# A change to a kernel

A Trainium2 kernel in Tile. Each change is traced through the code before it is run; then its result is given, and at the end why.

## The inputs

From the reference program:

~~~python
D_MODEL = 1024
BATCH = 1
SEQ = 1024
DEPTH = 1
N_META = 16
HEAD_DIM = 64
MIX_WIDTH = D_MODEL
W_A = MIX_WIDTH // 2
W_B = MIX_WIDTH - W_A
N_HEADS_A = W_A // HEAD_DIM
N_HEADS_B = W_B // HEAD_DIM
CONV_A_WIDTH = 3
CONV_B_WIDTH = 31
IN_PROJ_WIDTH = 3 * W_A + 2 * W_B
D_FF = ((8 * D_MODEL // 3 + 255) // 256) * 256
RMS_EPS = 1e-6
LN_EPS = 1e-5
kernel_name = "hybrid_shortconv_conformer_block"
_drawn_inputs = setup_inputs
def setup_inputs(seed: int = 0) -> dict:
    key = jax.random.key(seed)
    ks = jax.random.split(key, 20)
    f32 = jnp.float32
    def nrm(k, shape, scale):
        return jax.random.normal(k, shape, f32) * scale
    def gain(k, n):
        return jnp.ones((DEPTH, n), f32) + 0.05 * jax.random.normal(k, (DEPTH, n), f32)
    return {
        "x": jax.random.normal(ks[0], (BATCH, SEQ, D_MODEL), f32),
        "meta_tokens": nrm(ks[1], (N_META, D_MODEL), 1.0),
        "pre_mix_norm": gain(ks[2], D_MODEL),
        "w_in": nrm(ks[3], (DEPTH, D_MODEL, IN_PROJ_WIDTH), D_MODEL ** -0.5),
        "conv_a_w": nrm(ks[4], (DEPTH, CONV_A_WIDTH, W_A), CONV_A_WIDTH ** -0.5),
        "conv_b_w": nrm(ks[5], (DEPTH, CONV_B_WIDTH, W_B), CONV_B_WIDTH ** -0.5),
        "conv_b_bias": nrm(ks[6], (DEPTH, W_B), 0.02),
        "ln_b_gain": gain(ks[7], W_B),
        "ln_b_bias": nrm(ks[8], (DEPTH, W_B), 0.02),
        "w_out": nrm(ks[9], (DEPTH, MIX_WIDTH, D_MODEL), MIX_WIDTH ** -0.5),
        "post_mix_norm": gain(ks[10], D_MODEL),
        "pre_ffn_norm": gain(ks[11], D_MODEL),
        "w_gate": nrm(ks[12], (DEPTH, D_MODEL, D_FF), D_MODEL ** -0.5),
        "w_up": nrm(ks[13], (DEPTH, D_MODEL, D_FF), D_MODEL ** -0.5),
        "w_down": nrm(ks[14], (DEPTH, D_FF, D_MODEL), D_FF ** -0.5),
        "post_ffn_norm": gain(ks[15], D_MODEL),
    }
def setup_inputs(seed=0):
    import zlib
    import numpy as np
    out = dict(_drawn_inputs(seed))
    spreads = {}
    factors = {'conv_b_bias': 3.372, 'ln_b_bias': 6.503}
    for name, (base, spread) in spreads.items():
        noise = np.random.default_rng([zlib.crc32(name.encode()), seed]).standard_normal(out[name].shape)
        drawn = base * np.exp(spread * noise) if base else spread * noise
        out[name] = __import__('jax').numpy.asarray(drawn.astype(out[name].dtype))
    for name, factor in factors.items():
        out[name] = (out[name] * factor).astype(out[name].dtype)
    return out
~~~

## The kernel

This version passes the check below. Parts that the changes do not touch are left out, as marked.

~~~python
from contextlib import ExitStack
import concourse.bass as bass
import concourse.tile as tile
from concourse import mybir
from concourse.masks import make_identity
from concourse._compat import with_exitstack
F32 = mybir.dt.float32
F32R = mybir.dt.float32r
AF = mybir.ActivationFunctionType
ALU = mybir.AluOpType
PSUM = bass.MemoryType.PSUM
P = 128
D = 1024
SEQ = 1024
META = 16
PAD = 4
TT = PAD + META + SEQ
T3 = TT // 3
CA = 3
CB = 31
TC = SEQ + CA - 1
C3 = TC // 3
G0 = CB - 1 - META - PAD
DFF = 2816
KD = D // P
NF = DFF // P
NP = NF // 2
HALF = SEQ // 2
RMS_EPS = 1e-6
LN_EPS = 1e-5
RSCALE = -0.5
HEAD = (1, 8, 8, 8)
O_CA = 0
O_CB = O_CA + 4 * CA
O_CBB = O_CB + 4 * CB
O_LG = O_CBB + 4
O_LB = O_LG + 4
NPAR = O_LB + 4
LINE = 16
FILL = 104
NE = CB // 2 + 1
def lines(n):
    return -(-n // LINE) * LINE
@with_exitstack
def hybrid_block(ctx: ExitStack, tc: tile.TileContext, xT, x, w_first, w_in, w_out, w_gate, w_up, w_down, par, g_post, g_ffn, g_out, out):
    nc = tc.nc
    const = ctx.enter_context(tc.tile_pool(name="const", bufs=1))
    dram = ctx.enter_context(tc.tile_pool(name="dram", bufs=1, space=bass.MemoryType.DRAM))
    edge = ctx.enter_context(tc.tile_pool(name="edge", bufs=1, side="right"))
    edge.tile([P, 120], F32, name="edge")
    wp = ctx.enter_context(tc.tile_pool(name="wp", bufs=3))
    sm = ctx.enter_context(tc.tile_pool(name="sm", bufs=2))
    tp = ctx.enter_context(tc.tile_pool(name="tp", bufs=5))
    fill = ctx.enter_context(tc.tile_pool(name="fill", bufs=1))
    fill.tile([P, FILL], F32, name="fill")
    bp = ctx.enter_context(tc.tile_pool(name="bp", bufs=2))
    xs_ = ExitStack()
    xa = xs_.enter_context(tc.tile_pool(name="xa", bufs=8))
    p1 = ExitStack()
    gp = p1.enter_context(tc.tile_pool(name="gp", bufs=4))
    ct = p1.enter_context(tc.tile_pool(name="ct", bufs=2))
    fs = ExitStack()
    fp = fs.enter_context(tc.tile_pool(name="fp", bufs=1, side="right"))
    pa = ExitStack()
    aux = pa.enter_context(tc.tile_pool(name="aux", bufs=2, space=PSUM))
    px = ExitStack()
    ps1 = px.enter_context(tc.tile_pool(name="ps1", bufs=2, space=PSUM))
    order_ = ExitStack()
    order_.enter_context(tc.manual_schedule())
    ident = const.tile([P, P], F32, name="ident")
    ones = const.tile([P, P], F32R, name="ones")
    of = ones.bitcast(F32)
    nc.vector.memset(of, 1.0 / 512.0)
    pw = aux.tile([P, 512], F32, tag="a", name="warm")
    for n in (P,) * 7 + (P // 2,):
        nc.tensor.matmul(pw[:, :n], of, of[:, :n], start=True, stop=True)
    par_ = const.tile([P, lines(NPAR)], F32, name="pr")
    pr = par_[:, :NPAR]
    wsum = const.tile([P, 4, NE], F32, name="wsum")
    def big(name, dt=F32R, pool=None):
        return (pool or xg).tile([P, 4 * HALF], dt, tag="x", name=name)
    def row(pool, tag, name, n, dt=F32, **k):
        return pool.tile([P, n], dt, tag=tag, name=name, **k)
    def blocks(t):
        return t[:, : 4 * HALF].rearrange("p (a b) -> p a b", a=4)
    def mm3(o, lh, ll, rh, rl, start, stop, again=False):
        nc.tensor.matmul(o, lh, rh, start=start, stop=False, skip_group_check=again)
        nc.tensor.matmul(o, lh, rl, start=False, stop=False, skip_group_check=again)
        nc.tensor.matmul(o, ll, rh, start=False, stop=stop, skip_group_check=again)
# ... lines 90 to 92 left out
    def table(f):
        nc.scalar.activation(eps[:, 2:3], eps[:, 0:1], f)
    def rsqrt_n(ss, inv_n, e, n, name):
        v, s, t, r = (sm.tile([P, 16], F32, tag=c, name=f"{c}_{name}")[:, :n] for c in ("v", "s", "tt", "r"))
        at = eps[:, 0:1] if e == RMS_EPS else eps[:, 1:2]
        nc.scalar.activation(s, ss, AF.Abs_reciprocal_sqrt, scale=inv_n, bias=at)
        nc.vector.tensor_scalar(v, ss, inv_n, e, op0=ALU.mult, op1=ALU.add)
        nc.vector.tensor_tensor(t, s, s, op=ALU.mult)
        nc.vector.tensor_tensor(t, t, v, op=ALU.mult)
        nc.vector.scalar_tensor_tensor(r, t, 3.0, s, op0=ALU.subtract, op1=ALU.mult)
        return r
    xhb = [xa.tile([P, 2 * TT], F32R, tag="x", name=f"xh{j}").rearrange("p (a b) -> p a b", a=2) for j in range(4)]
    xlb = [xa.tile([P, 2 * TT], F32R, tag="x", name=f"xl{j}").rearrange("p (a b) -> p a b", a=2) for j in range(4)]
    xh = [xhb[k // 2][:, k % 2, :] for k in range(KD)]
    xl = [xlb[k // 2][:, k % 2, :] for k in range(KD)]
    UNITS = [(c, a) for a in range(1, 4) for c in "gv"] + [(c, a) for a in range(4) for c in "chb"]
    BASE = {"b": 0, "c": 4, "h": 8, "v": 12, "g": 16}
    raw_w, split_w = {}, {}
    def load_unit(u, cuts=(slice(0, D),)):
        ws = raw_w[u] = wp.tile([P, D], F32, tag="ws", name=f"ws_{u[0]}{u[1]}")
        for c in cuts:
            nc.sync.dma_start(ws[:, c], w_in[BASE[u[0]] + u[1]][:, c])
    def split_unit(u, eng=None):
        wh, wl = (wp.tile([P, D], F32R, tag=t, name=f"{t}_{u[0]}{u[1]}") for t in ("wh", "wl"))
        nc.scalar.copy(wh, raw_w[u])
        (eng or nc.gpsimd).tensor_tensor(wl, raw_w[u], wh.bitcast(F32), op=ALU.subtract)
        split_w[u] = [t.rearrange("p (k c) -> p k c", k=KD) for t in (wh, wl)]
    wu = {}
    def load_o(k):
        raw_w["o", k] = wp.tile([P, D], F32, tag="ws", name=f"ws_o{k}")
        nc.sync.dma_start(raw_w["o", k], w_out[k])
    def split_o(k, eng=None):
        if k in (3, 4):
            wu[k] = [held[k - 3][:, q, :] for q in range(2)]
        else:
            wu[k] = [wp.tile([P, D], F32R, tag=t, name=f"{t}_o{k}") for t in ("wh", "wl")]
        nc.scalar.copy(wu[k][0], raw_w["o", k])
        (eng or nc.vector).tensor_tensor(wu[k][1], raw_w["o", k], wu[k][0].bitcast(F32), op=ALU.subtract)
    def third(j):
        return slice(max(j * T3 - PAD, 0), (j + 1) * T3 - PAD)
    def load_x(k, cuts=(slice(None),)):
        t = row(gp, "g", f"xs{k}", G0 + TT)[:, G0 + PAD :] if k in (5, 6) else row(tp, "t", f"xs{k}", TT)[:, PAD:]
        for c in cuts:
            nc.sync.dma_start(t[:, c], xT[k][:, c])
        return t
    sa = [row(gp, "g", f"sa{j}", G0 + TT)[:, G0 + PAD :] for j in range(2)]
    def round_x(k, c=slice(None)):
        nc.scalar.activation(xh[k][:, PAD:][:, c], xs[k][:, c], AF.Copy, scale=mix[:, k : k + 1])
    def rest_x(k, c=slice(None)):
        nc.vector.scalar_tensor_tensor(xl[k][:, PAD:][:, c], xs[k][:, c], mix[:, k : k + 1], xh[k][:, PAD:][:, c].bitcast(F32), op0=ALU.mult, op1=ALU.subtract)
    def square_x(k):
        nc.scalar.activation(sa[k] if k < 2 else xs[k], xs[k], AF.Square)
    def add_x(k):
        nc.vector.tensor_tensor(sa[k % 2], sa[k % 2], xs[k], op=ALU.add)
    xs = {}
    FIRST = [("g", 0), ("v", 0), ("g", 1)]
    NU = len(FIRST) * P
    CUTS = [(0, 1), (1, 2), (2, 3), (3, 5), (5, 8)]
    raw_f = [bp.tile([P, 2 * SEQ], F32, tag="x", name=f"wf{i}") for i in range(2)]
    mix = raw_f[0][:, :KD]
    fh, fl = (fp.tile([P, KD * NU], F32R, tag=t, name=t) for t in ("fh", "fl"))
    for i, u in enumerate(FIRST):
        split_w[u] = [t.rearrange("p (k c) -> p k c", k=KD)[:, :, i * P : (i + 1) * P] for t in (fh, fl)]
    def first_raw(i):
        k0, k1 = CUTS[i]
        o = KD + k0 * NU if k0 < 5 else 0
        return raw_f[k0 // 5][:, o : o + (k1 - k0) * NU]
    def load_first(i, eng=None):
        k0, k1 = CUTS[i]
        if i:
            (eng or nc.sync).dma_start(first_raw(i), w_first[:, KD + k0 * NU : KD + k1 * NU])
        else:
            (eng or nc.sync).dma_start(raw_f[0][:, : KD + NU], w_first[:, : KD + NU])
    def split_first(i, lo=True, hi=True, eng=None):
        c = slice(CUTS[i][0] * NU, CUTS[i][1] * NU)
        if hi:
            (eng or nc.scalar.copy)(fh[:, c], first_raw(i))
        if lo:
            nc.vector.tensor_tensor(fl[:, c], first_raw(i), fh[:, c].bitcast(F32), op=ALU.subtract)
# ... lines 172 to 220 left out
    nc.vector.tensor_tensor(sa[0], sa[0], sa[1], op=ALU.add)
    def mm_k(p, w, k, t0, n, parts):
        for j in range(parts) if isinstance(parts, int) else parts:
            ts_ = slice(t0 + j * n, t0 + (j + 1) * n)
            mm3(p[:, j, :n], w[0][:, k], w[1][:, k], xh[k][:, ts_], xl[k][:, ts_], k == 0, k == KD - 1)
    pu = {(c, 0): ps1.tile([P, 3, 512], F32, tag="p", name=f"p_{c}0") for c in "gv"}
    pg1 = aux.tile([P, 512], F32, tag="a", name="p_g1a")
    def mm_first(u, k, parts=(0, 1, 2)):
        p = pg1.rearrange("p (a b) -> p a b", a=1) if u == FIRST[2] else pu[u]
        mm_k(p, split_w[u], k, 0, T3, (0,) if u == FIRST[2] else parts)
# ... lines 231 to 243 left out
    def three(t):
        return t.rearrange("p (a b) -> p a b", a=3)
# ... lines 246 to 256 left out
    def root_x():
        ss = pu["v", 1] = ps1.tile([P, 3, 512], F32, tag="p", name="p_v1")
# ... lines 259 to 274 left out
    def gate(a):
        sg[a] = row(tp, "t", f"sg{a}", TT)
        if a == 1:
            nc.vector.tensor_tensor(sg[a][:, :T3], pg1[:, :T3], rB[:, :T3], op=ALU.mult)
        j = a == 1
        nc.vector.tensor_tensor(three(sg[a])[:, j:], pu["g", a][:, j:, :T3], rB3[:, j:], op=ALU.mult)
        nc.scalar.activation(sg[a], sg[a], AF.Sigmoid)
        nc.gpsimd.tensor_tensor(sg[a], sg[a], rB, op=ALU.mult)
    def new_g(a):
        eo = row(gp, "g", f"g{a}", G0 + TT).rearrange("p (r n) -> p r n", r=2)
        nc.gpsimd.memset(eo[:, :, : G0 // 2], 0.0)
        gpad[a] = eo[:, 0], eo[:, 1]
        return eo[:, :, G0 // 2 :]
    def value(a):
        o3 = new_g(a)
        n = T3 // 2
        for i in range(3):
            nc.vector.tensor_tensor(o3[:, :, i * n : (i + 1) * n], pu["v", a][:, i, :T3].rearrange("p (n r) -> p r n", r=2), three(sg[a])[:, i].rearrange("p (n r) -> p r n", r=2), op=ALU.mult)
    zt = [bp.tile([P, 2, SEQ], F32, tag="x", name=f"z{a}") for a in range(2)]
# ... lines 294 to 296 left out
    def halves_of(a):
        return z[a][:, :HALF], z[a][:, HALF:]
    def conv_head(a, between=None):
        if HEAD[a] > 1:
            ze, zo = halves_of(a)
            o = gpad[a][1]
            nc.scalar.activation(zo, o[:, :HALF], AF.Identity, scale=wc(a, 0), bias=pr[:, O_CBB + a : O_CBB + a + 1])
            for i in range(1, HEAD[a]):
                t = ct.tile([P, HALF], F32, tag="ct", name=f"ct{a}{i}")
                nc.scalar.activation(t, o[:, i : i + HALF], AF.Copy, scale=wc(a, i))
                nc.gpsimd.tensor_tensor(zo, zo, t, op=ALU.add)
                if between and i == 4:
                    between()
    dd = {}
    def differences(a):
        e, o = gpad[a]
        dd[a] = ct.tile([P, (G0 + TT) // 2], F32, tag="d", name=f"d{a}")
        nc.gpsimd.tensor_tensor(dd[a], e, o, op=ALU.subtract)
        nc.gpsimd.tensor_tensor(e[:, 1:], e[:, 1:], o[:, :-1], op=ALU.subtract)
    def taps(src, w, first, n, init, acc, out):
        for i in range(first, n):
            nc.vector.scalar_tensor_tensor(out if i == n - 1 else acc, src[:, i : i + HALF], w(i), init if i == first else acc, op0=ALU.mult, op1=ALU.add)
            yield
    def by_turns(*gens):
        gens = list(gens)
        while gens:
            for g in gens[:]:
                if next(g, None) is None and g.gi_frame is None:
                    gens.remove(g)
                else:
                    yield
    def conv(a):
        e, o = gpad[a]
        ze, zo = halves_of(a)
        both = aux.tile([P, 512], F32, tag="a", name=f"ac{a}")
        if HEAD[a] > 1:
            nc.scalar.copy(both, zo)
        else:
            nc.scalar.activation(both, o[:, :HALF], AF.Identity, scale=wc(a, 0), bias=pr[:, O_CBB + a : O_CBB + a + 1])
        yield from taps(o, lambda i: wc(a, i), HEAD[a], NE, both, both, both)
        ae = aux.tile([P, 512], F32, tag="a", name=f"ae{a}")
        yield from by_turns(taps(dd[a], lambda i: wb(a, 2 * i), 0, NE, both, ae, ze), taps(e[:, 1:], lambda i: wb(a, 2 * i + 1), 0, NE - 1, both, both, zo))
    def all_taps():
        for a in range(4):
            yield from conv(a)
    conv_taps = all_taps()
    def tap(n):
        for i in range(n):
            next(conv_taps, None)
# ... lines 346 to 352 left out
    def after_c(a):
        cs[a] = row(tp, "t", f"cs{a}", TT)[:, :TC]
        nc.scalar.copy(three(cs[a]), pu["c", a][:, :, :C3])
        side_of(a).tensor_tensor(cs[a], cs[a], rC, op=ALU.mult)
    def after_h(a):
        nc.vector.tensor_tensor(three(cs[a]), pu["h", a][:, :, :C3], three(cs[a]), op=ALU.mult)
        cv[a] = row(tp, "t", f"cv{a}", TT)[:, :SEQ]
        nc.scalar.activation(cv[a], cs[a][:, 0:SEQ], AF.Copy, scale=wa(a, 0))
        for j in range(1, CA):
            u = row(tp, "t", f"u{a}{j}", TT)[:, :SEQ]
            nc.scalar.activation(u, cs[a][:, j : j + SEQ], AF.Copy, scale=wa(a, j))
            side_of(a).tensor_tensor(cv[a], cv[a], u, op=ALU.add)
        side_of(a).tensor_tensor(cv[a], cv[a], rS, op=ALU.mult)
    def after_b(a):
        y = big(f"y{a}", pool=rp)
        yh[a], yl[a] = y[:, :SEQ], y[:, SEQ:]
        for q in range(2):
            s = slice(q * HALF, (q + 1) * HALF)
            nc.vector.tensor_tensor(cv[a][:, s], pu["b", a][:, q, :], cv[a][:, s], op=ALU.mult)
        nc.scalar.copy(yh[a], cv[a])
        if a < 3:
            tap(3)
            rest_y(a)
    def rest_y(a):
        nc.vector.tensor_tensor(yl[a], cv[a], yh[a].bitcast(F32), op=ALU.subtract)
    after = {"g": gate, "v": value, "c": after_c, "h": after_h, "b": after_b}
    GEO = {"g": (0, T3, 3), "v": (0, T3, 3), "c": (T0 - CA + 1, C3, 3), "h": (T0 - CA + 1, C3, 3), "b": (T0, HALF, 2)}
    LN = [(hf, a) for hf in range(2) for a in range(4)]
    hs_ = [slice(hf * HALF, (hf + 1) * HALF) for hf in range(2)]
    ln = {}
    def add_up(srcs, mids, outs):
        for q in range(3):
            for hf in range(2):
                nc.vector.tensor_tensor(outs[hf] if q == 2 else mids[hf], srcs(hf, 0) if q == 0 else mids[hf], srcs(hf, q + 1), op=ALU.add)
    def two_parts(ts, hs, ls):
        for t, h, l in zip(ts, hs, ls):
            nc.scalar.copy(h, t)
            nc.vector.tensor_tensor(l, t, h.bitcast(F32), op=ALU.subtract)
    def mean(ps, hs, ls):
        for p, h, l in zip(ps, hs, ls):
            nc.tensor.matmul(p, ones, h, start=True, stop=False)
            nc.tensor.matmul(p, ones, l, start=False, stop=True)
    def ln_sum():
        ln["zs"] = [ct.tile([P, HALF], F32, tag="ct", name=f"zs{hf}") for hf in range(2)]
        ln["sp"] = [aux.tile([P, 512], F32, tag="a", name=f"zp{hf}") for hf in range(2)]
        add_up(lambda hf, a: z[a][:, hs_[hf]], ln["sp"], ln["zs"])
        ln["zh"] = [ct.tile([P, (G0 + TT) // 2], F32R, tag="d", name=f"zh{hf}")[:, :HALF] for hf in range(2)]
        zl = row(gp, "g", "zl", G0 + TT, F32R)
        ln["zl"] = [zl[:, c] for c in hs_]
        two_parts(ln["zs"], ln["zh"], ln["zl"])
    def ln_mean():
        ln["pm"] = [aux.tile([P, 512], F32, tag="a", name=f"pm{hf}") for hf in range(2)]
# ... lines 405 to 411 left out
        ln["sp"] = [aux.tile([P, 512], F32, tag="a", name=f"qp{hf}") for hf in range(2)]
        ln["sh"], ln["sl"] = [[ct.tile([P, n], F32R, tag=t, name=f"s{c}{hf}")[:, :HALF] for hf in range(2)] for c, t, n in (("h", "d", (G0 + TT) // 2), ("l", "ct", HALF))]
        add_up(lambda hf, a: ln["sq"][hf, a], ln["sp"], [ln["sq"][hf, 0] for hf in range(2)])
        two_parts([ln["sq"][hf, 0] for hf in range(2)], ln["sh"], ln["sl"])
    def ln_var():
        ln["pv"] = [aux.tile([P, 512], F32, tag="a", name=f"pv{hf}") for hf in range(2)]
        mean(ln["pv"], ln["sh"], ln["sl"])
        for hf in range(2):
            s, s2, pv = ln["sq"][hf, 1], ln["sq"][hf, 2], ln["pv"][hf]
            nc.scalar.activation(s, pv, AF.Abs_reciprocal_sqrt, bias=eps[:, 1:2])
            nc.scalar.activation(s2, s, AF.Square)
            nc.vector.scalar_tensor_tensor(s2, pv, LN_EPS, s2, op0=ALU.add, op1=ALU.mult)
            nc.vector.scalar_tensor_tensor(pv, s2, 3.0, s, op0=ALU.subtract, op1=ALU.mult)
        table(AF.Silu)
    def ln_apply():
        for a in range(4):
            for hf in range(2):
                zz = z[a][:, hs_[hf]]
                nc.vector.scalar_tensor_tensor(zz, zz, RSCALE, ln["pv"][hf], op0=ALU.mult, op1=ALU.mult)
            nc.scalar.activation(z[a], z[a], AF.Silu, scale=pr[:, O_LG + a : O_LG + a + 1], bias=pr[:, O_LB + a : O_LB + a + 1])
    gB = {}
    def gains():
        for name, src in (("post", g_post), ("ffn", g_ffn)):
            t = row(tp, "t", f"gB_{name}", TT)[:, :D]
            nc.sync.dma_start(t, src.broadcast_to([P, D]))
            gB[name] = t
    def scale_gains():
        for t in gB.values():
            nc.scalar.mul(t, t, RSCALE)
    def start_g():
        root_x()
        nc.gpsimd.tensor_tensor(r2, rB, rB, op=ALU.mult)
        nc.vector.tensor_tensor(sg[0], sg[0], rB, op=ALU.mult)
        nc.scalar.activation(sg[0], sg[0], AF.Sigmoid)
        nc.vector.tensor_tensor(sg[0], sg[0], rB, op=ALU.mult)
        o3 = new_g(0)
        nc.vector.tensor_tensor(o3, vs.rearrange("p (n r) -> p r n", r=2), sg[0].rearrange("p (n r) -> p r n", r=2), op=ALU.mult)
        differences(0)
    def some(*fs):
        return lambda: [f() for f in fs]
    def begin(a, n, between=None):
        def f():
            differences(a)
            tap(n)
            conv_head(a, between)
        return f
    taps_ = {1: 13, 3: 14, 5: 14, 7: 16, 9: 10, 10: 16, 11: 14}
    LEAD_IN = {i: (lambda n=n: tap(n)) for i, n in taps_.items()}
    LEAD_IN.update({2: begin(1, 14), 4: begin(2, 14, lambda: split_unit(UNITS[6])), 6: some(lambda: conv_head(3), lambda: tap(14)), 8: some(lambda: differences(3), lambda: tap(14))})
    LEAD_IN.update({12: lambda: tap(40), 13: ln_sum, 16: ln_apply, 17: gains})
    AT = {(0, 2): start_g, (14, 1): ln_mean, (15, 3): ln_var}
    for i, u in enumerate(UNITS):
# ... lines 464 to 478 left out
        if u not in pu:
            pu[u] = ps1.tile([P, 3, 512], F32, tag="p", name=f"p_{u[0]}{u[1]}")
# ... lines 481 to 484 left out
        if i == 0:
            fs.close()
            ya = ExitStack()
            rp = ctx.enter_context(tc.tile_pool(name="rp", bufs=4, side="right", reuse_waits="tile"))
# ... lines 489 to 497 left out
    xg = ctx.enter_context(tc.tile_pool(name="xg", bufs=8, reuse_waits="tile"))
    se = ctx.enter_context(tc.tile_pool(name="se", bufs=2))
    p2 = ExitStack()
    hp = p2.enter_context(tc.tile_pool(name="hp", bufs=3))
    jp = ya.enter_context(tc.tile_pool(name="jp", bufs=2))
    banks = [ctx.enter_context(tc.tile_pool(name=f"b{i}", bufs=1, space=PSUM, reuse_waits="tile")) for i in range(8)]
    def bank(i, name):
        return banks[i].tile([P, 512], F32, tag="p", name=name)
    OUT_BANKS = [(2, 3), (7, 4), (5, 6)]
    held = [xg.tile([P, 2, D], F32R, tag="x", name=f"w_o{k}") for k in (3, 4)]
# ... lines 508 to 518 left out
    hd = [dram.tile([P, D], F32, tag=f"hd{i}", name=f"hd{i}") for i in range(KD)]
    def leave_psum(i, p, s1, col):
        jk = jp.tile([P, D], F32, tag="jk", name=f"jk{i}", bufs=3)
        for q in range(2):
            d = slice(q * 512, (q + 1) * 512)
            sq = jp.tile([P, 512], F32, tag="sq", name=f"sq{i}{q}")
            nc.scalar.activation(sq, p[q], AF.Square, accum_out=s1[:, 4 * q + col : 4 * q + col + 1])
            nc.vector.tensor_tensor(jk[:, d], p[q], gB["post"][:, d], op=ALU.mult)
        return jk
    raw = {}
    def residual_x(i):
        h = hp.tile([P, D], F32, tag="h", name=f"h{i}")
        nc.sync.dma_start(h, x[i * P : (i + 1) * P, :])
        return h
    def norms(grp, left, s1, hs, between=None, first=None, parts=False):
        n_ = len(grp)
        v = sm.tile([P, 16], F32, tag="s2", name=f"pm{grp[0]}")
        nc.vector.tensor_tensor(v[:, :n_], s1[:, 0:n_], s1[:, 4 : 4 + n_], op=ALU.add)
        r = rsqrt_n(v[:, :n_], 1.0 / D, RMS_EPS, n_, f"pm{grp[0]}")
        if first:
            first()
        v2 = sm.tile([P, 16], F32, tag="s2", name=f"pf{grp[0]}")
        n = {}
        for q, i in enumerate(grp):
            nc.vector.scalar_tensor_tensor(hs[i], left[i], r[:, q : q + 1], hs[i], op0=ALU.mult, op1=ALU.add)
            n[i] = row(tp, "t", f"hn{i}", TT)[:, :D]
            nc.scalar.activation(n[i], hs[i], AF.Square, accum_out=v2[:, q : q + 1])
            nc.sync.dma_start(hd[i], hs[i])
        if between:
            between()
        r = rsqrt_n(v2[:, :n_], 1.0 / D, RMS_EPS, n_, f"pf{grp[0]}")
        last = [lambda q=q, i=i: nc.vector.scalar_tensor_tensor(n[i], hs[i], r[:, q : q + 1], gB["ffn"], op0=ALU.mult, op1=ALU.mult) for q, i in enumerate(grp)]
        if parts:
            return n, last
        for f in last:
            f()
        return n
    def turn(i, n, at=(0, 1)):
        c = slice((i % 4) * P, (i % 4 + 1) * P)
        for q in range(2):
            pt = bank(at[q], f"pt{i}_{q}")
            for k in range(4):
                nc.tensor.transpose(pt[:, k * P : (k + 1) * P], n[:, (4 * q + k) * P : (4 * q + k + 1) * P], ident)
            p4 = pt.rearrange("p (a b) -> p a b", a=4)
            nc.scalar.copy(raw[q, i // 4][:, :, c], p4)
    xd = {i: dram.tile([P, D], F32, tag=f"xd{i}", name=f"xd{i}") for i in range(6)}
    def send(i, n, t):
        nc.vector.transpose(t.rearrange("p (j k q) -> p j k q", j=4, k=8), n.rearrange("p (k j q) -> p j k q", k=8, j=4))
        nc.sync.dma_start(xd[i], t)
    def fetch(i, n):
        for j in range(4):
            src = xd[i].rearrange("(i r) (j x) -> j r i x", i=4, j=4)[j]
            nc.sync.dma_start(n[32 * j : 32 * j + 32].rearrange("r (i x) -> r i x", i=4), src)
    def receive(i, n):
        c = slice((i % 4) * P, (i % 4 + 1) * P)
        split4 = lambda t: t[:, :, c].rearrange("p k (i q) -> p k i q", i=4)
        for q in range(2):
            n4 = n.rearrange("p (i k q) -> p k i q", i=4, k=8)[:, 4 * q : 4 * q + 4]
            if q == 0 and i < 4:
                nc.scalar.copy(split4(B11[0]), n4)
                nc.vector.tensor_tensor(split4(B11[1]), n4, split4(B11[0]).bitcast(F32), op=ALU.subtract)
            nc.scalar.copy(split4(raw[q, i // 4]), n4)
    st = None
    free = [5, 6, 7, 4, 0, 1, 2, 3]
    def piece(name):
        return st.tile([P, 512], F32, tag="s", name=name)
    def add(o, a, b, eng=None):
        (eng or nc.vector).tensor_tensor(o, a, b, op=ALU.add)
    def sub(o, a, b, eng=None):
        (eng or nc.vector).tensor_tensor(o, a, b, op=ALU.subtract)
    def mul(o, a, b, eng=None):
        (eng or nc.vector).tensor_tensor(o, a, b, op=ALU.mult)
    n_ops = [0]
    def operand_hi(src, name, place=None):
        pool, tag = place or (wp, ("wh", "wl")[n_ops[0] % 2])
        t = pool.tile([P, 2, 512], F32R, tag=tag, name=f"op_{name}", bufs=3)
        if not place:
            n_ops[0] += 1
        nc.scalar.copy(t[:, 0, :], src)
        return t
    def halves(f, o, a, b):
        for h in range(2):
            s = slice(2 * h, 2 * h + 2)
            f(o[:, s, :], a[:, s, :], b[:, s, :])
    names = ("A11", "A12", "A22", "S1", "S2", "S3", "S4")
    gd = {n: [dram.tile([P, 2, 512], F32R, tag=f"gd{n}_{j}", name=f"gd{n}_{j}") for j in range(NP)] for n in names}
    class Pair:
        def __init__(self, j):
            self.j, self.u, self.pb, self.at, self.v = j, {}, {}, {}, {}
            if j > 2:
                for i in range(2):
                    self.load(i)
        def load(self, i, ms=(0, 1)):
            j = self.j
            for m, src in [(m, (w_gate, w_up)[m]) for m in ms]:
                if i == 1 or ((m, j % 2) == (0, 0) if j > 1 else (m, j) == (1, 1)):
                    t = row(tp, "t", f"u{j}{m}{i}", TT)[:, :D]
                else:
                    t = wp.tile([P, D], F32, tag="ws", name=f"u{j}{m}{i}")
                nc.sync.dma_start(t, src[i * NP + j])
                self.u[m, i] = t
        def a_side(self, n, m):
            a11, a12 = self.u[m, 0][:, :512], self.u[m, 0][:, 512:]
            if n not in (1, 2):
                a21, a22 = self.u[m, 1][:, :512], self.u[m, 1][:, 512:]
            if n == 1:
                s = a11
            elif n == 6:
                add(a21, a21, a22)
                sub(a11, a21, a11)
                s = a11
            elif n == 2:
                s = a12
            elif n == 5:
                s = a21
            elif n == 7:
                sub(a21, a22, a11)
                s = a21
            elif n == 3:
                sub(a12, a12, a11)
                s = a12
            else:
                s = a22
            return s
        def product(self, n, ops):
            where = {1: "x1", 2: "x1", 6: "y1", 5: "y2", 7: "x2", 4: "x2", 3: "y3"}[n]
            for m in range(2):
                if n not in (2, 4):
                    self.at[where, m] = free.pop(0)
                    self.pb[where, m] = bank(self.at[where, m], f"{where}{self.j}{m}")
                p = self.pb[where, m]
                ks = [slice(k * P, (k + 1) * P) for k in range(4)]
                if n == 6 and self.j == 0:
                    for q, (l, r) in enumerate(((0, 0), (1, 0), (0, 1))):
                        for k in range(4):
                            nc.tensor.matmul(p, ops[m][:, l, ks[k]], X[n][r][:, k, :], start=q == 0 and k == 0, stop=q == 2 and k == 3)
                    continue
                for k in range(4):
                    mm3(p, ops[m][:, 0, ks[k]], ops[m][:, 1, ks[k]], X[n][0][:, k, :], X[n][1][:, k, :], n not in (2, 4) and k == 0, k == 3, n in (2, 4))
            def left():
                for m in range(2):
                    self.leave(n, m, self.pb[where, m])
                    if n not in (1, 7):
                        free.append(self.at[where, m])
            return left
        def leave(self, n, m, p):
            v, j = self.v, self.j
            if n == 1:
                v["U2", m] = piece(f"U2{j}{m}") if j % 2 else se.tile([P, 512], F32, tag="s", name=f"U2{j}{m}")
                nc.scalar.copy(v["U2", m], p)
            elif n == 6:
                add(v["U2", m], p, v["U2", m])
            elif n == 2:
                if m == 0:
                    v["G11"] = piece(f"G11{j}")
                    nc.scalar.activation(v["G11"], p, AF.Silu)
                else:
                    mul(v["G11"], p, v["G11"])
            elif n == 5:
                v["U4", m] = piece(f"U4{j}{m}")
                add(v["U4", m], p, v["U2", m])
            elif n == 7:
                v["C22", m] = piece(f"C22{j}{m}")
                add(v["C22", m], p, v["U4", m])
                self.glu("C22", m)
            elif n == 3:
                add(v["U4", m], p, v["U4", m])
                self.glu("U4", m)
            else:
                add(v["U2", m], p, v["U2", m])
                self.glu("U2", m)
                if m == 1 and 1 < j < NP - 1:
                    self.sums(nc.gpsimd)
        def glu(self, c, m):
            v = self.v
            if m == 0:
                nc.scalar.activation(v[c, 0], v[c, 0], AF.Silu)
            else:
                mul(v[c, 0], v[c, 0], v[c, 1], None if self.j < 2 or (self.j, c) == (NP - 1, "U2") else nc.gpsimd)
        def split(self, *names):
            for name in names:
                t, o = self.v.pop(name), gd[name][self.j]
                hi = HI[0][:, n_hi[0] % 4, :]
                n_hi[0] += 1
                nc.scalar.copy(hi, t)
                sub(t.bitcast(F32R), t, hi.bitcast(F32))
                nc.sync.dma_start(o[:, 0, :].bitcast(F32), hi.bitcast(F32))
                nc.sync.dma_start(o[:, 1, :].bitcast(F32), t)
        def sums(self, eng=None):
            v = self.v
            v["A11"], v["A12"], v["S3"], v["A22"] = v["G11"], v["U2", 0], v["U4", 0], v["C22", 0]
            v["S1"] = piece(f"GS1{self.j}")
            add(v["S1"], v["S3"], v["A22"], eng)
            sub(v["S3"], v["A11"], v["S3"], eng)
            v["S2"] = piece(f"GS2{self.j}")
            sub(v["S2"], v["S1"], v["A11"], eng)
            v["S4"] = piece(f"GS4{self.j}")
            sub(v["S4"], v["A12"], v["S2"], eng)
            for k in [k for k in v if k not in names]:
                del v[k]
    def group(grp, ks, at):
        pm = {i: [bank(b, f"po{i}{q}") for q, b in enumerate(OUT_BANKS[j])] for j, i in enumerate(grp)}
        def mm(i, k):
            c = slice(i * P, (i + 1) * P)
            for q in range(2):
                d = slice(q * 512, (q + 1) * 512)
                mm3(pm[i][q], yh[k][:, c], yl[k][:, c], wu[k][0][:, d], wu[k][1][:, d], k == ks[0], k == ks[-1])
        for s, k in enumerate(ks[:-2]):
            at.get(s, lambda: None)()
            for i in grp:
                mm(i, k)
        at.get(6, lambda: None)()
        for i in grp:
            for k in ks[-2:]:
                mm(i, k)
        s1 = sm.tile([P, 16], F32, tag="s1", name=f"s1_{grp[0]}")
        return s1, {i: leave_psum(i, pm[i], s1, q) for q, i in enumerate(grp)}
    def ahead(k=None, n=None):
        def f():
            if k is not None:
                split_o(k)
            if n is not None:
                load_o(n)
        return f
    up, middle = list(range(KD)), [5, 6, 7, 3, 4, 0, 1, 2]
    load_o(4)
    hs = {i: residual_x(i) for i in (0, 1, 2)}
    pairs = {j: Pair(j) for j in range(3)}
    s1, left = group((0, 1, 2), up, {0: ahead(3, 5), 1: ahead(4, 6), 2: lambda: [ahead(5, 7)(), scale_gains(), table(AF.Abs_reciprocal_sqrt)], 3: ahead(6, 0), 4: ahead(7, 1), 6: ahead(None, 2)})
    B11 = [blocks(big(f"B11{j}", pool=bp)) for j in "hl"]
    for q in range(2):
        raw[q, 0] = blocks(big(f"raw{q}0", F32))
    hn = norms((0, 1, 2), left, s1, hs)
    for i in range(3):
        send(i, hn[i], left[i])
    for i in range(3):
        fetch(i, hn[i])
    def turns(*grp, at=(0, 1)):
        return lambda: [turn(i, hn.pop(i), at if q else (0, 1)) for q, i in enumerate(grp)]
    def back(i):
        return lambda: receive(i, hn.pop(i))
    hs = {i: residual_x(i) for i in (3, 4, 5)}
    s1, left = group((3, 4, 5), middle, {1: ahead(0, 5), 2: ahead(1, 6), 3: lambda: [ahead(2, 7)(), back(0)()], 4: back(1), 5: back(2)})
    hn, last_mul = norms((3, 4, 5), left, s1, hs, parts=True)
    def turned(i):
        t = big(f"xt{i}", F32, rp)[:, :D]
        send(i, hn[i], t)
    last_mul[0]()
    turned(3)
    last_mul[1]()
    n_hi = [0]
    X = {1: B11}
    def t1_sum(i):
        c = slice(i * P, (i + 1) * P)
        r11, r12 = raw[0, 0], raw[0, 1]
        sub(r11[:, :, c], r12[:, :, c], r11[:, :, c])
    def t2_sum(i):
        c = slice(i * P, (i + 1) * P)
        sub(T2r[:, :, c], r22[:, :, c], r11[:, :, c])
    def t2_hi(i):
        c = slice(i * P, (i + 1) * P)
        nc.scalar.copy(X[6][0][:, :, c], T2r[:, :, c])
    def t2_lo(i):
        c = slice(i * P, (i + 1) * P)
        sub(X[6][1][:, :, c], T2r[:, :, c], X[6][0][:, :, c].bitcast(F32))
    def split_lo(o, src):
        for h in range(2):
            s = slice(2 * h, 2 * h + 2)
            sub(o[1][:, s, :], src[:, s, :], o[0][:, s, :].bitcast(F32))
    def pair(name, pools):
        return [blocks(big(f"{name}{j}", pool=p)) for j, p in zip("hl", pools)]
    def copy_hi(o, src):
        for h in range(2):
            s = slice(2 * h, 2 * h + 2)
            nc.scalar.copy(o[0][:, s, :], src[:, s, :])
# ... lines 794 to 796 left out
    LEAD = 2
    def a_high(s, *places):
        if s >= len(order) or s in made:
            return
        j, n = order[s]
        if j > 1 and n == 1 and j + 1 < NP:
            pairs[j + 1] = Pair(j + 1)
        src = sums.pop(s, None) or [pairs[j].a_side(n, m) for m in range(2)]
        made[s] = [operand_hi(src[m], f"{n}_{j}{m}", places[m] if places else None) for m in range(2)]
        high[s] = src
    def a_low(s):
        for m, src in enumerate(high.pop(s, ())):
            sub(made[s][m][:, 1, :], src, made[s][m][:, 0, :].bitcast(F32))
    def a_side(s, *places):
        a_high(s, *places)
        a_low(s)
    def step1():
        ahead(5)()
        last_mul[2]()
    def step2():
        split_o(6)
        pairs[0].load(0)
        fetch(3, hn[3])
        turned(4)
    def step3():
        split_o(7)
        pairs[1].load(0, (0,))
        turned(5)
    def early():
        for q in range(2):
            raw[q, 1] = blocks(big(f"raw{q}1", F32))
        pairs[1].load(0, (1,))
        for i in (4, 5):
            fetch(i, hn[i])
        back(3)()
        a_side(0)
        a_side(1, (hp, "h"), (jp, "jk"))
        X[2] = pair("B21", (rp, rp))
        copy_hi(X[2], raw[1, 0])
        split_lo(X[2], raw[1, 0])
    hs = {i: residual_x(i) for i in (6, 7)}
    s1, left = group((6, 7), up, {1: step1, 2: step2, 3: step3, 6: early})
    r11, r21, r12, r22 = raw[0, 0], raw[1, 0], raw[0, 1], raw[1, 1]
    T2r = blocks(big("T2r", F32))
    results = {s: pairs[order[s][0]].product(order[s][1], made.pop(s)) for s in range(2)}
    def between():
        pairs[0].load(1)
        results[0]()
        a_side(2)
    turned_back = hn
    hn = norms((6, 7), left, s1, hs, between, lambda: [receive(i, turned_back.pop(i)) for i in (4, 5)])
    del left, hs
    table(AF.Silu)
    ya.close()
    p2.close()
    rq = ctx.enter_context(tc.tile_pool(name="rq", bufs=1, side="right", reuse_waits="tile"))
    st = ctx.enter_context(tc.tile_pool(name="st", bufs=11, reuse_waits="tile"))
    X[6] = pair("T2", (rq, None))
    a_side(3)
    for f in (t1_sum, t2_sum, t2_hi, t2_lo):
        for i in range(2):
            f(i)
    def t1():
        X[5] = pair("T1", (None, rp))
        copy_hi(X[5], r11)
        split_lo(X[5], r11)
    def t3():
        halves(sub, r12, r22, r12)
        X[7] = pair("T3", (rp, None))
        T4.append(blocks(big("T4l")))
        copy_hi(X[7], r12)
        split_lo(X[7], r12)
    def b22():
        T4.append(blocks(big("T4h")))
        X[3] = pair("B22", (None, None))
        copy_hi(X[3], r22)
        split_lo(X[3], r22)
    def t4():
        l, h = T4
        X[4] = h, l
        halves(sub, r21, r21, T2r)
        copy_hi(X[4], r21)
        split_lo(X[4], r21)
        HI.append(blocks(big("HI")))
    HI, T4 = [], []
    WB = {}
    last_gain = []
    def load_b(b, g):
        n_ = min(4, NP - 4 * g)
        pool = {(0, 0): bp, (0, 1): bp, (0, 2): rq, (1, 0): rp, (2, 1): rp, (2, 2): rp, (3, 1): rp}.get((b, g))
        t = WB[b, g] = blocks(big(f"wb{b}{g}", F32, pool))
        src = w_down[4 * g : 4 * g + n_, :, b // 2, b % 2 * 512 : (b % 2 + 1) * 512]
        for k in range(n_) if b == 0 else (slice(0, n_),):
            nc.sync.dma_start(t[:, k, :], src[k]) if b == 0 else nc.scalar.dma_start(t[:, k, :], src.rearrange("j p c -> p j c"))
    def load_pair(j, i):
        return lambda: pairs[j].load(i)
# ... lines 893 to 897 left out
    def load(n, an, j, tag):
        if (n, j) not in loads:
            if n == 4 and j >= NP - 2:
                if not late_a:
                    late_a.append(blocks(big("a4")))
                k = 2 * (j - NP + 2)
                loads[n, j] = late_a[0][:, k : k + 2, :]
            else:
                loads[n, j] = wp.tile([P, 2, 512], F32R, tag=tag, name=f"a{n}_{j}")
            nc.gpsimd.dma_start(loads[n, j], gd[an][j])
    for s, (j, n) in enumerate(order):
        if s < 2:
            continue
        done = pairs[j].product(n, made.pop(s))
        if s == 2:
            results.pop(1)()
            turns(6, 7, at=(2, 3))()
            sums[4] = [pairs[0].a_side(6, m) for m in range(2)]
        if s == len(order) - 1:
            load(1, "A11", 2, "ws")
            load(1, "A11", 3, "wh")
        if s > 2:
            a_high(s + LEAD)
        results.pop(s - 1, lambda: None)()
        if s == 2:
            for f in (t1_sum, t2_sum):
                for i in range(2, 4):
                    f(i)
            a_side(4)
            for f in (t2_hi, t2_lo):
                for i in range(2, 4):
                    f(i)
        if s == len(order) - 3:
            for q in range(2):
                load(1, "A11", q, "ws")
        for f in extra.get(s, ()):
            f()
        a_low(s + LEAD)
        if s in (13, 16):
            pairs[s == 16].sums()
        if s in first_splits:
            pairs[first_splits[s][0]].split(*first_splits[s][1:])
        elif j > 2:
            pairs[j - 1].split(*later_splits.get(n, ()))
        if (j, n) == (NP - 1, 2):
            last_gain.append(row(tp, "t", "gB_out", TT)[:, :D])
            nc.scalar.dma_start(last_gain[0], g_out.broadcast_to([P, D]))
        if j == NP - 1:
            for b, g in {6: ((0, 0), (0, 1)), 2: ((0, 2),), 5: ((1, 0),), 7: ((1, 1),)}.get(n, ()):
                load_b(b, g)
        results[s] = last = done
    rest = {3: "A11", 7: "S1", 14: "A12", 18: "S2", 25: "S3", 27: "S4", 29: "A22"}
    gO = last_gain[0]
    g0, g1 = gO[:, :512], gO[:, 512:]
    hold = {}
    def keep(n, pool):
        if n not in hold:
            hold[n] = blocks(big(n, F32, pool))
        return hold[n]
    free += [i for i in range(8) if i not in free]
    QX = [bank(free[i], f"qx{i}") for i in range(4)]
    QY = [bank(free[4 + i], f"qy{i}") for i in range(4)]
    ssq = [[sm.tile([P, 16], F32, tag="sp", name=f"sp{t}{dh}", bufs=4) for dh in range(2)] for t in range(2)]
    def squares(i, dh, src):
        jk = piece(f"jo{i}{dh}")
        nc.scalar.activation(jk, src, AF.Square, accum_out=ssq[i // 4][dh][:, i % 4 : i % 4 + 1])
    hr = {}
    def residual(ti):
        hr[ti] = row(tp, "t", f"hr{ti}", TT)[:, :D]
        (nc.scalar if ti < 4 else nc.sync).dma_start(hr[ti], hd[ti])
    def scale(ti, r, y, q):
        dq = slice(q * 512, (q + 1) * 512)
        nc.vector.scalar_tensor_tensor(y, y, r, hr[ti][:, dq], op0=ALU.mult, op1=ALU.add)
        nc.sync.dma_start(out[ti * P : (ti + 1) * P, dq], y)
    def use_b(b, g):
        for j in range(4 * g, min(4 * g + 4, NP)):
            wd[j][b] = WB[b, g][:, j % 4, :]
    work, made = [], {}
    later_b = {3: (1, 2), 12: (2, 0), 14: (2, 1), 16: (2, 2), 19: (3, 0), 21: (3, 1), 23: (3, 2)}
    def down(n, an, bside, banks, begin, leave, held=2):
        for j in range(NP - held):
            work.append([n, j, an, bside, [(banks[i], i, j, begin and j == 0, False, not begin, None) for i in range(4)]])
        for j in range(NP - held, NP - 1):
            work.append([n, j, an, bside, []])
        work.append([n, NP - 1, an, bside, [(banks[i], i, j, False, j == NP - 1, not begin, leave) for i in range(4) for j in range(NP - held, NP)]])
    AHEAD = 4
    def load_step(s):
        if s < len(work):
            n, j, an = work[s][:3]
            load(n, an, j, ("ws", "wh")[s // 3 % 2])
    ready = {}
    def bsum(s):
        if s < len(work):
            ready[s] = work[s][3](work[s][1])
    def sides(s):
        bsum(s + 1)
        if s < len(work):
            n, j = work[s][:2]
            b = ready.pop(s)
            if (n, j) not in made:
                side(n, j, b)
    def side(n, j, b):
        if n == 4 and j >= NP - 6:
            k = j - NP + 6
            if k % 2 == 0:
                late_b.append(blocks(big(f"db{n}_{j}", pool=(bp, bp, rp)[k // 2])))
            t = late_b[-1][:, k % 2 * 2 : k % 2 * 2 + 2, :]
        else:
            t = wp.tile([P, 2, 512], F32R, tag="wl", name=f"db{n}_{j}")
        nc.scalar.copy(t[:, 0, :], b)
        sub(t[:, 1, :], b, t[:, 0, :].bitcast(F32))
        made[n, j] = t
# ... lines 1010 to 1057 left out
    after = []
    def in_place(f, o, a, b):
        def made(j):
            f(wd[j][o], wd[j][a], wd[j][b])
            return wd[j][o]
        return made
    def leave5(i, p):
        nc.scalar.copy(keep("E5", None)[:, i, :], p)
    def leave1(i, p):
        nc.scalar.copy(keep("E1", None)[:, i, :], p)
    def leave2(i, p):
        squares(i, 0, p)
        mul(keep("D11", None)[:, i, :], p, g0)
    def leave6(i, p):
        E1, E5 = hold["E1"], hold["E5"]
        add(E1[:, i, :], p, E1[:, i, :])
        sub(E5[:, i, :], E1[:, i, :], E5[:, i, :])
    def leave7(i, p):
        t = keep("D22", None)[:, i, :]
        add(t, p, hold["E1"][:, i, :])
        add(p, p, hold["E5"][:, i, :])
        squares(4 + i, 1, t)
        return lambda: mul(t, t, g1)
    def finish3():
        tot = sm.tile([P, 16], F32, tag="tot", name="tot0")
        add(tot[:, :4], ssq[0][0][:, :4], ssq[0][1][:, :4])
        r = rsqrt_n(tot[:, :4], 1.0 / D, RMS_EPS, 4, "out0")
        def one(ti):
            for q, t in enumerate(("D11", "E1")):
                scale(ti, r[:, ti : ti + 1], hold[t][:, ti, :], q)
            residual(4 + ti)
        after.extend([lambda ti=ti: one(ti) for ti in range(4)])
    def leave3(i, p):
        t = hold["E1"][:, i, :]
        add(t, p, t)
        squares(i, 1, t)
        if i == 3:
            after.append(finish3)
        return lambda: mul(t, t, g1)
    def finish4(rest):
        for f in rest:
            f()
        known = sm.tile([P, 16], F32, tag="tot", name="known")
        nc.vector.tensor_scalar(known[:, :4], ssq[1][1][:, :4], 1.0 / D, RMS_EPS, op0=ALU.mult, op1=ALU.add)
        for i in range(4):
            p, y, c = QX[i], hold["E5"][:, i, :], slice(i, i + 1)
            squares(4 + i, 0, p)
            v, s, t, r = (sm.tile([P, 16], F32, tag=n, name=f"{n}_out{4 + i}")[:, :1] for n in ("v", "s", "tt", "r"))
# ... lines 1106 to 1125 left out
_OUT = (1, SEQ, D)
def kernel(**inputs):
# ... lines 1128 to 1131 left out
    def cols(v, n):
        v = v.reshape(-1, n, P)
        return np.transpose(v, (2, 1, 0)).reshape(P, -1)
# ... lines 1135 to 1146 left out
    def units(w, n):
        return w.reshape(KD, P, n, P).transpose(2, 1, 0, 3).reshape(n, P, D)
    w_in_u = units(a["w_in"][0], 20)
    first = np.stack([w_in_u[u].reshape(P, KD, P) for u in (16, 12, 17)], axis=2).reshape(P, -1)
# ... lines 1151 to 1166 left out
    args = [nc.dram_tensor(k, v.shape, mybir.dt.from_np(v.dtype), kind="ExternalInput").ap() for k, v in arrays.items()]
    args.append(nc.dram_tensor("out", (SEQ, D), F32, kind="ExternalOutput").ap())
# ... lines 1169 to 1173 left out
~~~

## The check

Each version is built for the chip and then run in the instruction-level simulator with its race detector on. The run must end, and the outputs must be finite and agree with the reference within bounds. A version can fail by a data race, a semaphore race, a deadlock, NaN or inf, wrong values, a read of memory that it has not written, or a refusal by the build. The simulator fills memory that was never written with NaN and refuses most reads of bytes that still belong to an earlier tile. Tile gives a tile its slot at its first write; tiles of one tag take their slots in the order in which the code first writes them, while other ready work may be reordered; a deadlock over slots is found when the kernel is built.

## Change 1, to the kernel above

~~~diff
--- before.py
+++ after.py
@@ -122,11 +122,15 @@
         raw_w["o", k] = wp.tile([P, D], F32, tag="ws", name=f"ws_o{k}")
         nc.sync.dma_start(raw_w["o", k], w_out[k])
     def split_o(k, eng=None):
+        split_o_hi(k)
+        split_o_lo(k, eng)
+    def split_o_hi(k):
         if k in (3, 4):
             wu[k] = [held[k - 3][:, q, :] for q in range(2)]
         else:
             wu[k] = [wp.tile([P, D], F32R, tag=t, name=f"{t}_o{k}") for t in ("wh", "wl")]
         nc.scalar.copy(wu[k][0], raw_w["o", k])
+    def split_o_lo(k, eng=None):
         (eng or nc.vector).tensor_tensor(wu[k][1], raw_w["o", k], wu[k][0].bitcast(F32), op=ALU.subtract)
     def third(j):
         return slice(max(j * T3 - PAD, 0), (j + 1) * T3 - PAD)
@@ -561,7 +565,7 @@
                 nc.tensor.transpose(pt[:, k * P : (k + 1) * P], n[:, (4 * q + k) * P : (4 * q + k + 1) * P], ident)
             p4 = pt.rearrange("p (a b) -> p a b", a=4)
             nc.scalar.copy(raw[q, i // 4][:, :, c], p4)
-    xd = {i: dram.tile([P, D], F32, tag=f"xd{i}", name=f"xd{i}") for i in range(6)}
+    xd = {i: dram.tile([P, D], F32, tag=f"xd{i}", name=f"xd{i}") for i in range(5)}
     def send(i, n, t):
         nc.vector.transpose(t.rearrange("p (j k q) -> p j k q", j=4, k=8), n.rearrange("p (k j q) -> p j k q", k=8, j=4))
         nc.sync.dma_start(xd[i], t)
@@ -600,6 +604,7 @@
         for h in range(2):
             s = slice(2 * h, 2 * h + 2)
             f(o[:, s, :], a[:, s, :], b[:, s, :])
+    late = []
     names = ("A11", "A12", "A22", "S1", "S2", "S3", "S4")
     gd = {n: [dram.tile([P, 2, 512], F32R, tag=f"gd{n}_{j}", name=f"gd{n}_{j}") for j in range(NP)] for n in names}
     class Pair:
@@ -655,8 +660,10 @@
                     continue
                 for k in range(4):
                     mm3(p, ops[m][:, 0, ks[k]], ops[m][:, 1, ks[k]], X[n][0][:, k, :], X[n][1][:, k, :], n not in (2, 4) and k == 0, k == 3, n in (2, 4))
-            def left():
+            def left(parts=(0, 1)):
                 for m in range(2):
+                    if (0 if n == 1 or (n, m) == (2, 0) else 1) not in parts:
+                        continue
                     self.leave(n, m, self.pb[where, m])
                     if n not in (1, 7):
                         free.append(self.at[where, m])
@@ -694,7 +701,10 @@
             if m == 0:
                 nc.scalar.activation(v[c, 0], v[c, 0], AF.Silu)
             else:
-                mul(v[c, 0], v[c, 0], v[c, 1], None if self.j < 2 or (self.j, c) == (NP - 1, "U2") else nc.gpsimd)
+                if self.j < 2:
+                    late.append(lambda: mul(v[c, 0], v[c, 0], v[c, 1]))
+                else:
+                    mul(v[c, 0], v[c, 0], v[c, 1], None if (self.j, c) == (NP - 1, "U2") else nc.gpsimd)
         def split(self, *names):
             for name in names:
                 t, o = self.v.pop(name), gd[name][self.j]
@@ -754,18 +764,11 @@
     for i in range(3):
         fetch(i, hn[i])
     def turns(*grp, at=(0, 1)):
-        return lambda: [turn(i, hn.pop(i), at if q else (0, 1)) for q, i in enumerate(grp)]
+        return lambda: [turn(i, hn.pop(i), at if q or len(grp) == 1 else (0, 1)) for q, i in enumerate(grp)]
     def back(i):
         return lambda: receive(i, hn.pop(i))
     hs = {i: residual_x(i) for i in (3, 4, 5)}
     s1, left = group((3, 4, 5), middle, {1: ahead(0, 5), 2: ahead(1, 6), 3: lambda: [ahead(2, 7)(), back(0)()], 4: back(1), 5: back(2)})
-    hn, last_mul = norms((3, 4, 5), left, s1, hs, parts=True)
-    def turned(i):
-        t = big(f"xt{i}", F32, rp)[:, :D]
-        send(i, hn[i], t)
-    last_mul[0]()
-    turned(3)
-    last_mul[1]()
     n_hi = [0]
     X = {1: B11}
     def t1_sum(i):
@@ -810,41 +813,61 @@
     def a_side(s, *places):
         a_high(s, *places)
         a_low(s)
+    def turned(i):
+        send(i, hn[i], big(f"xt{i}", F32, rp)[:, :D])
+    def between_5():
+        split_o_lo(5)
+        pairs[0].load(0, (0,))
     def step1():
-        ahead(5)()
-        last_mul[2]()
+        n, muls = norms((3, 4, 5), left, s1, hs, between_5, lambda: split_o_hi(5), True)
+        hn.update(n)
+        pairs[1].load(0, (1,))
+        muls[0]()
+        turned(3)
+        hn_muls.extend(muls[1:])
     def step2():
         split_o(6)
-        pairs[0].load(0)
+        pairs[0].load(0, (1,))
         fetch(3, hn[3])
-        turned(4)
+        for f in hn_muls:
+            f()
     def step3():
         split_o(7)
         pairs[1].load(0, (0,))
-        turned(5)
+        turned(4)
+        for i in (6, 7):
+            hs[i] = residual_x(i)
+    def step4():
+        X[2] = pair("B21", (rp, rp))
+        b21_hi(slice(0, 3 * P))
+    def b21_hi(c):
+        nc.scalar.copy(X[2][0][:, :, c], raw[1, 0][:, :, c])
+    def b21_lo(c):
+        sub(X[2][1][:, :, c], raw[1, 0][:, :, c], X[2][0][:, :, c].bitcast(F32))
     def early():
         for q in range(2):
             raw[q, 1] = blocks(big(f"raw{q}1", F32))
-        pairs[1].load(0, (1,))
-        for i in (4, 5):
-            fetch(i, hn[i])
+        a_side(0)
+        b21_lo(slice(0, 3 * P))
         back(3)()
-        a_side(0)
+        b21_hi(slice(3 * P, 4 * P))
+        b21_lo(slice(3 * P, 4 * P))
+        turns(5, at=(5, 6))()
+        fetch(4, hn[4])
         a_side(1, (hp, "h"), (jp, "jk"))
-        X[2] = pair("B21", (rp, rp))
-        copy_hi(X[2], raw[1, 0])
-        split_lo(X[2], raw[1, 0])
-    hs = {i: residual_x(i) for i in (6, 7)}
-    s1, left = group((6, 7), up, {1: step1, 2: step2, 3: step3, 6: early})
+    hn_muls = []
+    s1, left = group((6, 7), up, {1: step1, 2: step2, 3: step3, 4: step4, 6: early})
     r11, r21, r12, r22 = raw[0, 0], raw[1, 0], raw[0, 1], raw[1, 1]
     T2r = blocks(big("T2r", F32))
     results = {s: pairs[order[s][0]].product(order[s][1], made.pop(s)) for s in range(2)}
     def between():
         pairs[0].load(1)
-        results[0]()
-        a_side(2)
-    turned_back = hn
-    hn = norms((6, 7), left, s1, hs, between, lambda: [receive(i, turned_back.pop(i)) for i in (4, 5)])
+        a_low(2)
+    def first():
+        a_high(2)
+        back(4)()
+    hn.update(norms((6, 7), left, s1, hs, between, first))
+    results.pop(0)()
     del left, hs
     table(AF.Silu)
     ya.close()
@@ -917,8 +940,10 @@
             load(1, "A11", 2, "ws")
             load(1, "A11", 3, "wh")
         if s > 2:
+            left = results.pop(s - 1)
+            left((0,))
             a_high(s + LEAD)
-        results.pop(s - 1, lambda: None)()
+            left((1,))
         if s == 2:
             for f in (t1_sum, t2_sum):
                 for i in range(2, 4):
@@ -933,6 +958,9 @@
         for f in extra.get(s, ()):
             f()
         a_low(s + LEAD)
+        for f in late:
+            f()
+        late.clear()
         if s in (13, 16):
             pairs[s == 16].sums()
         if s in first_splits:
~~~

### Trace

1. Hunks in order.
 - `split_o` becomes `split_o_hi` (ACT, allocates wp tags `wh`/`wl`) plus `split_o_lo` (DVE).
 - `xd` shrinks to keys 0..4 in DRAM.
 - `late = []` is added.
 - `left(parts)` filters the PSUM leaves.
 - `glu` with j<2 defers its mul into `late`.
 - `turns` honours `at` for a single tile.
 - `norms((3,4,5))` moves into `step1`, with `split_o_hi(5)` and `between_5` inside it.
 - The u110 load (tp) moves to `step1`, and the u000/u010 loads (tag `ws`) are divided.
 - h6/h7 (hp) load in `step3`; B21 (rp) starts in `step4`.
 - Row tile 5 goes through `turn` on banks 5 and 6 instead of xd[5].
 - `a_high(2)` and `a_low(2)` are separated, and `results[0]` runs after the last `norms`.
 - The loop calls `left((0,))`, `a_high`, `left((1,))`, and flushes `late` after `a_low`.

2. Names first. Does `step1` see the right `left`, `s1`, `hs`? It runs inside `group((6, 7), ...)`, before `s1, left =` is rebound, so all three still belong to group (3,4,5). `hn` is then the first group's dict, emptied by `back(0..2)`, and `hn.update(n)` gives it 3,4,5. `hn_muls` is bound before `group` is called. `step3` adds keys 6 and 7 to `hs`. Deleting a closed-over name is legal, and `left` is bound again in the loop.

3. Is xd[5] still reached? `send` runs for 0,1,2 and, through `turned`, for 3 and 4; `fetch` runs for 0..4. No use of key 5 remains.

4. hn by key: `back(3)` and `turns(5)` pop in `early`, and `back(4)` pops in `first`. The update with 6,7 follows and `turns(6, 7)` pops those. hn[5] has its gain applied by `hn_muls` in `step2`, before the transposes. hn[3] is sent in `step1` and fetched in `step2`; hn[4] is multiplied in `step2`, sent in `step3` and fetched in `early`.

5. Does `turn(5)` fill what `receive(5)` filled? c = P:2P and q = 0,1 write `raw[q, 1][:, :, c]`. `receive` writes B11 only for i<4, so nothing is missing. With one element, `at` is (5,6). Group (6,7) holds banks 2,3,7,4 open. Banks 5 and 6 belonged to tile 5 of the previous group and were left by `leave_psum`. The first product pops 5 and 6 from `free` and is ordered behind the copies out by the bank tiles. The Trainium skill says accumulate bits are per bank and quadrant, so the open sums in 2,3,7,4 are untouched.

6. tp has five slots: gB_post, gB_ffn, hn3, hn4, hn5. The load of u110 (m=1, j=1 gives the tp branch) is now sixth, in `step1`. Can it lock up? gB_post is needed until the `leave_psum` of 6,7. If the sync queue keeps code order, u110 stands in front of the xd[3] store and `fetch(3)`, so hn3 and hn4 cannot be the ones to go. That leaves hn5, released by the PE transposes of `turn(5)`.

7. Follow that chain.
 - PE needs k=0..5 first. wu[0..2] and the held 3,4 were split in group two. wu[5] comes from `split_o_hi(5)` and `split_o_lo(5)`, before u110, from ws_o5 loaded a group earlier.
 - DVE needs the transpose of hn3 into xt3 (slot of y0, free after k=0), then `split_o_lo(6)` (ws_o6 loaded, o1's slot free after k=1), then the two muls.
 - Banks 5,6 are free by then.
 - None of these waits on a DMA behind u110. PE transposes hn5, its slot goes free and u110 lands; then xd[3], u010 and `fetch(3)` follow.
 `a_side(0)` on ACT waits for u010, but PE does not need it to reach `turn(5)`. If ready sync work may pass u110 instead, hn3 can also free a slot. There is no cycle on either reading.

8. Does slot allocation tolerate a release written later in the code? The passing version wrote xt3 before group (6,7)'s reads of y0, with all four rp slots held by y0..y3, and wrote u110 ahead of `back(3)`. So the wait is resolved from other queues, and step 7 needs nothing else.

9. rp: xt3 takes y0 (after k=0) and xt4 takes y1 (`step3`, after k=2). B21h is first written in `step4` after k=3 and B21l in `early`; y2 and y3 are free. B21 columns: `b21_hi` covers 0:3P in `step4`, and raw[1,0] there was filled by receives 0..2. The last P columns follow `back(3)`, hi then lo. Every column of both halves is written before product n=2.

10. xg: raw[0,1] and raw[1,1] are now first written in `early`, ahead of k=6,7. The held weights of k=3 and 4 are finished by then, giving two slots. T2r still comes later. Even a wait for k=6,7 would not close a loop, since `split_o(6)` and `split_o(7)` precede `early`.

11. hp: h6 and h7 follow the muls of 4,5, and the operand in tag `h` is the third slot. jk: jk3..5 are last read in `norms`, then come the operand, jk6 and jk7. wp `ws`: o5→u000, o6→u010, o7→u100, each load after its split. wp `wh`/`wl`: o5,o6,o7, operands of step 0 after k=5, operands of step 2 after k=6; all follow in code.

12. `a_high(2)` in `first`: could it need `u[m, 1]`, loaded only in `between`? The `order` lines are left out. The old `early` used pair 1's load before `a_side(1)`, `sums[4]` is pair 0's n=6, and n=2 accumulates onto n=1's banks, whose copy `results[0]` came after product 1. So step 1 is (1,1), and step 2 fits n=2, which reads only a12 of `u[m, 0]`. `results.pop(0)()` still precedes the product at s=2, so U2 is copied before accumulation. Its U2 tile uses `se`, open already.

13. Loop: at s=2, result 1 is popped as before. At s=3, `results.pop(2)` exists, likewise mid-loop, and at the last s the s-1 entry exists. For n=1 both leaves run in part 0; for n=2 m=0 runs then m=1; otherwise both run in part 1. Each leave runs exactly once. `a_high` neither pops `free` nor takes a `st` piece, so bank order and piece order stay the same.

14. `late`: Silu on v[c,0] is issued at m=0, the add to v[c,1] precedes the deferred mul, and the flush comes before `sums()` at 13 and 16 and before any `split`. So keys still exist and no reader sees the unmultiplied value in the printed lines. `extra` lies in omitted lines, before the flush; no printed line shows it reading these. A late leave after the loop has j=10 and does not defer.

15. New operands: the partial-column fp32 copy and subtract have the form of `t2_hi`/`t2_lo`; the transpose is the existing fp32 one with `ident`. SBUF pool sizes are unchanged.

16. Forecast: nothing fails in the printed lines. The riskiest access is the early u110 load into a full tp. It is closed by `turns(5, at=(5, 6))()`, which frees hn5 from PE alone. Residual doubt lies in slot handling there and in the omitted `order`/`extra` lines.

Verdict before the run: it passes the check (chance of passing: 79 in 100).

### Result

The version passed the check. It also gave the right result on a Trainium2 chip.

## Why change 1 passed

A near version deadlocked:

~~~text
DeadlockException: Deadlock detected!
Tile hn5_2860 (needed by I-2861, InstActivation from kernel.py::549) is waiting for a slot of tag 't' of pool 'tp' (bufs=5); all of that tag's slots are held by gB_ffn_2128, gB_post_2126, hn3_2852, hn4_2856, u110_2834.
If the tiles on a line above must be live at the same time, raise bufs= for their tag or give some of them another tag.
  line 1197, in kernel: with tile.TileContext(nc, schedule_with_timeline_sim=True) as tc:
~~~

From that version to this one:

~~~diff
--- before.py
+++ after.py
@@ -820,7 +820,7 @@
         pairs[0].load(0, (0,))
     def step1():
-        pairs[1].load(0, (1,))
         n, muls = norms((3, 4, 5), left, s1, hs, between_5, lambda: split_o_hi(5), True)
         hn.update(n)
+        pairs[1].load(0, (1,))
         muls[0]()
         turned(3)
~~~

Pool `tp` has `bufs=5`. At `step1`, `gB_post` and `gB_ffn` hold two slots, so `norms((3, 4, 5), ...)` must get the other three for hn3, hn4 and hn5. It needs all three together: each `nc.scalar.activation(n[i], hs[i], AF.Square, accum_out=...)` feeds one `rsqrt_n`, and the muls that lead to hn3's and hn4's release need its result.

The near version put `pairs[1].load(0, (1,))` before `norms`. By `(m, j) == (1, 1)` that load writes u110 in tag `t`. Its message lists the five holders as the two gains, hn3, hn4 and u110, with hn5's activation waiting. u110's reader, by the `order` that step 12 infers `a_side(1, (hp, "h"), (jp, "jk"))` in `early`, comes later and could not free it.

Here the load follows `hn.update(n)`, so hn5 is written fifth and u110 sixth. u110 can wait: `turns(5, at=(5, 6))()` reads hn5 on PE once `hn_muls` has run, and its printed prerequisites need no data from u110. Which tile really gave u110 its slot is not shown; hn5 is likely.

The rule, that slots of a tag go in the order of first writes, comes from the check's text; the message shows the result.

The trace in hindsight. The outcome and its main reason held. Step 6 decided it, by counting gB_post, gB_ffn, hn3, hn4, hn5 and then u110 "sixth" in five slots; step 7 followed the release through `turn(5)`. The trace did not say that u110 written before `norms` would lock up, which the near run shows.

One line of step 7 is wrong in a detail: it has the held 3 and 4 split in group two, but `ahead(3, 5)` and `ahead(4, 6)` split them in the first group, `group((0, 1, 2), ...)`. Only wu[0..2] were split in group two. All are still split before PE needs them in group (6,7), so the argument stands. Recounted: banks 2,3,7,4 open and 5,6 free, rp slots y0 to y3, five `xd` tiles, one leave per m.

Step 12 inferred `order` from left-out lines, and step 14 left `extra` open. The pass settles for this build that slots resolve, and the checker met no fault in those lines. The separate chip run gave the right result.

To carry over. When a load is moved near a group that must hold several tiles of one tag at once, list that tag's first writes in code order against `bufs`, and, if the moved tile takes one of the slots ahead of the group's last tile, check that its release does not lie behind that last tile.
